# A change to a kernel

A Trainium2 kernel in Tile. Each change is traced through the code before it is run; then its result is given, and at the end why.

## The inputs

From the reference program:

~~~python
D_MODEL = 2048
BATCH = 1
SEQ = 512
DEPTH = 1
PLE_DIM = 256
ATTN_WIDTH = D_MODEL // 2
CONV_WIDTH = D_MODEL - ATTN_WIDTH
HEAD_DIM = 64
N_Q_HEADS = ATTN_WIDTH // HEAD_DIM
N_KV_HEADS = 4
GQA_GROUP = N_Q_HEADS // N_KV_HEADS
KV_WIDTH = N_KV_HEADS * HEAD_DIM
WINDOW = 128
BLOCK = 128
ROT_DIM = HEAD_DIM // 4
ROPE_THETA = 500000.0
CONV_K = 3
CONV_GROUPS = 16
EPS = 1e-6
NEG_INF = -1e30
SEG_WIDTHS = (ATTN_WIDTH, KV_WIDTH, KV_WIDTH, ATTN_WIDTH,
              CONV_WIDTH, CONV_WIDTH, CONV_WIDTH, CONV_WIDTH)
IN_WIDTH = sum(SEG_WIDTHS)
SPLITS = [int(v) for v in np.cumsum(SEG_WIDTHS)[:-1]]
kernel_name = "hymba_swa_sink_shortconv_ple"
_drawn_inputs = setup_inputs
def setup_inputs(seed: int = 0) -> dict:
    key = jax.random.key(seed)
    ks = jax.random.split(key, 16)
    f32 = jnp.float32
    nrm = lambda k, shape, scale: jax.random.normal(k, shape, f32) * scale
    return {
        "x": nrm(ks[0], (BATCH, SEQ, D_MODEL), 1.0),
        "p": nrm(ks[1], (DEPTH, BATCH, SEQ, PLE_DIM), 1.0),
        "norm_gain": 1.0 + nrm(ks[2], (DEPTH, D_MODEL), 0.02),
        "w_in": nrm(ks[3], (DEPTH, D_MODEL, IN_WIDTH), D_MODEL ** -0.5),
        "q_norm_gain": 1.0 + nrm(ks[4], (DEPTH, HEAD_DIM), 0.02),
        "k_norm_gain": 1.0 + nrm(ks[5], (DEPTH, HEAD_DIM), 0.02),
        "attn_sinks": nrm(ks[6], (DEPTH, N_Q_HEADS), 0.5),
        "conv_w": nrm(ks[7], (DEPTH, CONV_K, CONV_WIDTH), CONV_K ** -0.5),
        "w_out": nrm(ks[8], (DEPTH, D_MODEL, D_MODEL), D_MODEL ** -0.5),
        "ple_gate_norm_gain": 1.0 + nrm(ks[9], (DEPTH, D_MODEL), 0.02),
        "w_ple_gate": nrm(ks[10], (DEPTH, D_MODEL, D_MODEL), D_MODEL ** -0.5),
        "b_ple_gate": nrm(ks[11], (DEPTH, D_MODEL), 0.01),
        "w_ple_proj": nrm(ks[12], (DEPTH, PLE_DIM, D_MODEL), PLE_DIM ** -0.5),
        "ple_norm_gain": 1.0 + nrm(ks[13], (DEPTH, D_MODEL), 0.02),
    }
def setup_inputs(seed=0):
    import zlib
    import numpy as np
    out = dict(_drawn_inputs(seed))
    spreads = {}
    factors = {'norm_gain': 3.79,
     'q_norm_gain': 180.33,
     'k_norm_gain': 154.707,
     'attn_sinks': 200.0,
     'ple_gate_norm_gain': 200.0,
     'b_ple_gate': 200.0,
     'ple_norm_gain': 200.0}
    for name, (base, spread) in spreads.items():
        noise = np.random.default_rng([zlib.crc32(name.encode()), seed]).standard_normal(out[name].shape)
        drawn = base * np.exp(spread * noise) if base else spread * noise
        out[name] = __import__('jax').numpy.asarray(drawn.astype(out[name].dtype))
    for name, factor in factors.items():
        out[name] = (out[name] * factor).astype(out[name].dtype)
    return out
~~~

## The kernel

This version passes the check below.

~~~python
from contextlib import ExitStack
import numpy as np
import concourse.bass as bass
import concourse.tile as tile
from concourse import mybir
from concourse._compat import with_exitstack
F32 = mybir.dt.float32
F32R = mybir.dt.float32r
AF = mybir.ActivationFunctionType
ALU = mybir.AluOpType
P = 128
T = 512
D = 2048
KT = D // P
NB = T // P
HD = 64
NH = 16
NKV = 4
ROT = 16
EPS = 1e-6
NEG = -1e30
TQ, TK, TV, TGA, TCB, TCC, TCH, TGC = 0, 8, 10, 12, 20, 28, 36, 44
NIN = 52
def f32(ap):
    return ap.bitcast(F32)
@with_exitstack
def hymba_layer(ctx: ExitStack, tc: tile.TileContext, io):
    nc = tc.nc
    PSUM = bass.MemoryType.PSUM
    ctx.enter_context(tc.manual_schedule(engines={mybir.EngineType.PE}))
    const = ctx.enter_context(tc.tile_pool(name="const", bufs=1))
    big = ctx.enter_context(tc.tile_pool(name="big", bufs=64))
    wraw = ctx.enter_context(tc.tile_pool(name="wraw", bufs=3))
    wsp = ctx.enter_context(tc.tile_pool(name="wsp", bufs=2))
    ps_g = ctx.enter_context(tc.tile_pool(name="ps_g", bufs=2, space=PSUM))
    ps_s = ctx.enter_context(tc.tile_pool(name="ps_s", bufs=1, space=PSUM))
    ps_t = ctx.enter_context(tc.tile_pool(name="ps_t", bufs=2, space=PSUM))
    ps_o = ctx.enter_context(tc.tile_pool(name="ps_o", bufs=1, space=PSUM))
    ps_m = ctx.enter_context(tc.tile_pool(name="ps_m", bufs=1, space=PSUM))
    rowp = ctx.enter_context(tc.tile_pool(name="rowp", bufs=3))
    small = ctx.enter_context(tc.tile_pool(name="small", bufs=4))
    dram = ctx.enter_context(tc.tile_pool(name="dram", bufs=1, space=bass.MemoryType.DRAM))
    def cload(name, shape):
        t = const.tile(shape, F32, name=name)
        nc.gpsimd.dma_start(t, io[name])
        return t
    order = [TQ + i for i in range(8)]
    for i in range(8):
        order += [TCC + i, TCH + i, TCB + i]
    order += [TGA + i for i in range(8)] + [TGC + i for i in range(8)]
    jobs = [io["w_kv"][i] for i in range(8)]
    jobs += [io["w_in"][t, hf] for t in order for hf in range(2)]
    jobs += [io["w_out"][t, hf] for t in range(KT) for hf in range(2)]
    jobs += [io["w_ple_proj"][i] for i in range(4)]
    jobs += [io["w_ple_gate"][t, hf] for t in range(KT) for hf in range(2)]
    raws, splits = {}, {}
    RAW_AHEAD, SPLIT_AHEAD = 2, 1
    def want(i):
        for j in range(min(i + RAW_AHEAD + 1, len(jobs))):
            if j not in raws:
                raws[j] = wraw.tile([P, 8, P], F32, name="raw")
                nc.sync.dma_start(raws[j], jobs[j])
        for j in range(min(i + SPLIT_AHEAD + 1, len(jobs))):
            if j not in splits:
                wh = wsp.tile([P, 8, P], F32R, name="wh")
                wl = wsp.tile([P, 8, P], F32R, name="wl")
                nc.scalar.copy(wh, raws[j])
                nc.vector.tensor_tensor(wl, raws[j], f32(wh), op=ALU.subtract)
                splits[j] = (wh, wl)
        return splits[i]
    def split_tile(src, scale=None, name="s"):
        h = big.tile([P, T], F32R, tag="big", name=name + "h")
        l = big.tile([P, T], F32R, tag="big", name=name + "l")
        if scale is None:
            nc.scalar.copy(h, src)
            nc.vector.tensor_tensor(l, src, f32(h), op=ALU.subtract)
        else:
            nc.scalar.activation(h, src, AF.Copy, scale=scale)
            nc.vector.scalar_tensor_tensor(l, src, scale, f32(h), op0=ALU.mult, op1=ALU.subtract)
        return h, l
    later = []
    clock = [0]
    def at(when, fn):
        later.append((when, len(later), fn))
    def tick():
        clock[0] += 1
        for item in sorted(x for x in later if x[0] <= clock[0]):
            later.remove(item)
            item[2]()
    def flush():
        while later:
            tick()
    def mm3(ps, wh, wl, ah, al, first, last):
        nc.tensor.matmul(ps, wh, ah, start=first, stop=False)
        nc.tensor.matmul(ps, wh, al, start=False, stop=False)
        nc.tensor.matmul(ps, wl, ah, start=False, stop=last)
    job = [0]
    def next_job():
        job[0] += 1
        return want(job[0] - 1)
    def gemm_tile(acts):
        ps = ps_g.tile([P, T], F32, name="psg")
        for hf in range(2):
            wh, wl = next_job()
            for kk in range(8):
                k = hf * 8 + kk
                mm3(ps, wh[:, kk, :], wl[:, kk, :], *acts[k], k == 0, k == KT - 1)
                if kk % 2:
                    tick()
        return ps
    norm_g = const.tile([P, KT], F32, name="norm_gain")
    nc.scalar.dma_start(norm_g, io["norm_gain"])
    start = ExitStack()
    stage = start.enter_context(tc.tile_pool(name="stage", bufs=2))
    xt = []
    for k in range(KT):
        x_k = stage.tile([P, T], F32, name="x", bufs=6)
        nc.scalar.dma_start(x_k, io["x"][k])
        xt.append(x_k)
    ident = cload("ident", [P, P])
    gate_g = cload("ple_gate_norm_gain", [P, KT])
    gate_b = cload("b_ple_gate", [P, KT])
    ple_g = cload("ple_norm_gain", [P, KT])
    ind = cload("ind", [P, 2])
    qg, kg = cload("q_norm_gain", [P, 2]), cload("k_norm_gain", [P, 2])
    sink = cload("attn_sinks", [P, NH])
    convw = cload("conv_w", [P, 3, 8])
    half_neg = const.tile([P, 16], F32, name="half_neg")
    nc.gpsimd.memset(half_neg, -0.5)
    ones2 = const.tile([P, 2], F32, name="ones2")
    nc.gpsimd.memset(ones2, 1.0)
    nsink = const.tile([P, NH], F32, name="nsink")
    nc.vector.tensor_scalar(nsink, sink, -1.0, None, op0=ALU.mult)
    def rstd(src, n, width, out):
        ms = small.tile([P, 16], F32, name="ms")
        nc.vector.tensor_scalar(ms[:, :width], src, 1.0 / n, EPS, op0=ALU.mult, op1=ALU.add)
        nc.gpsimd.tensor_tensor(out, ms[:, :width], half_neg[:, :width], op=ALU.pow)
    def rstd_rows(acc, n, name):
        pm = ps_m.tile([P, T], F32, name="psm")
        for b in range(NB):
            nc.tensor.matmul(pm[:, 2 * b : 2 * b + 2], acc[:, b * P : (b + 1) * P], ones2, start=True, stop=True)
        r = const.tile([P, NB], F32, name="r_" + name)
        rstd(pm[:, 0 : 2 * NB : 2], n, NB, r)
        rb = big.tile([P, NB, P], F32, tag="big", name="rb")
        nc.vector.tensor_copy(rb, r.unsqueeze(2).broadcast_to([P, NB, P]))
        pb = ps_m.tile([P, T], F32, name="psm")
        for b in range(NB):
            nc.tensor.transpose(pb[:, b * P : (b + 1) * P], rb[:, b, :], ident)
        out = rowp.tile([P, T], F32, tag="rows", name="rows_" + name)
        nc.scalar.copy(out, pb)
        return r, out
    acc = stage.tile([P, T], F32, name="acc_x", bufs=1)
    hs = []
    kv_ps = [pool.tile([P, T], F32, name=nm) for pool, nm in ((ps_g, "psg"), (ps_t, "pst")) for _ in range(2)]
    for k in range(KT):
        if k % 2 == 0:
            wh, wl = next_job()
        hs.append(split_tile(xt[k], norm_g[:, k : k + 1], name="hs"))
        for t in range(4):
            b = (k % 2) * 4 + t
            mm3(kv_ps[t], wh[:, b, :], wl[:, b, :], *hs[k], k == 0, k == KT - 1)
        if k == 0:
            nc.scalar.activation(acc, xt[0], AF.Square)
        else:
            sq = stage.tile([P, T], F32, name="sq_x")
            nc.scalar.activation(sq, xt[k], AF.Square)
            nc.vector.tensor_tensor(acc, acc, sq, op=ALU.add)
    want(job[0])
    rx_tok, rx = rstd_rows(acc, D, "x")
    rx2 = rowp.tile([P, T], F32, tag="rows", name="rows_xx")
    nc.vector.tensor_tensor(rx2, rx, rx, op=ALU.mult)
    rx2_tok = const.tile([P, NB], F32, name="rx2_tok")
    nc.vector.tensor_tensor(rx2_tok, rx_tok, rx_tok, op=ALU.mult)
    start.close()
    mixraw = [None] * 16
    with ExitStack() as att:
        tab = att.enter_context(tc.tile_pool(name="tab", bufs=1))
        ap = att.enter_context(tc.tile_pool(name="ap", bufs=2))
        cw = att.enter_context(tc.tile_pool(name="cw", bufs=2))
        mask = tab.tile([P, 2 * P], F32, name="mask")
        nc.gpsimd.dma_start(mask, io["mask"])
        cos = tab.tile([P, T], F32, name="cos")
        sin = tab.tile([P, T], F32, name="sin")
        nc.gpsimd.dma_start(cos, io["cos"])
        nc.gpsimd.dma_start(sin, io["sin"])
        half = ROT // 2
        shuf = [i + half if i < half else i - half if i < ROT else i for i in range(32)]
        vv = tab.tile([P, NB, NKV, 2, HD], F32R, name="vv")
        nscale = tab.tile([P, NB, NH], F32, name="nscale")
        def squares(ps):
            sq = big.tile([P, T], F32, tag="big", name="sqh")
            nc.scalar.activation(sq, ps, AF.Square)
            return sq
        def head_scale(sq, out):
            pm = ps_m.tile([P, T], F32, name="psm")
            for b in range(NB):
                nc.tensor.matmul(pm[:, 2 * b : 2 * b + 2], sq[:, b * P : (b + 1) * P], ind, start=True, stop=True)
            ms = small.tile([P, NB, 2], F32, name="msh")
            sums = pm[:, : 2 * NB].rearrange("p (b h) -> p b h", h=2)
            nc.vector.tensor_tensor(ms, sums, rx2_tok.unsqueeze(2).broadcast_to([P, NB, 2]), op=ALU.mult)
            nc.vector.tensor_scalar(ms, ms, 1.0 / HD, EPS, op0=ALU.mult, op1=ALU.add)
            nc.gpsimd.tensor_tensor(ms, ms, half_neg[:, : 2 * NB].rearrange("p (b h) -> p b h", h=2), op=ALU.pow)
            nc.vector.tensor_tensor(out, ms, rx_tok.unsqueeze(2).broadcast_to([P, NB, 2]), op=ALU.mult)
        def rotate(ps, g):
            t1 = big.tile([P, T], F32, tag="big", name="rot")
            sh = cw.tile([P, T], F32, tag="cw", name="shf", bufs=4)
            nc.vector.stream_shuffle(sh, ps, shuf)
            nc.vector.scalar_tensor_tensor(t1, ps, g[:, 0:1], cos, op0=ALU.mult, op1=ALU.mult)
            nc.vector.scalar_tensor_tensor(sh, sh, g[:, 1:2], sin, op0=ALU.mult, op1=ALU.mult)
            nc.vector.tensor_tensor(t1, t1, sh, op=ALU.add)
            return t1
        khh, kll = [None] * NKV, [None] * NKV
        for t in range(2):
            ps = kv_ps[t]
            sq = squares(ps)
            kr = rotate(ps, kg)
            r = small.tile([P, NB, 2], F32, name="rk")
            def scale_k(sq=sq, r=r):
                head_scale(sq, r)
            def finish_k(t=t, kr=kr, r=r):
                rb = cw.tile([P, NB, 2, HD], F32, tag="cw", name="rkb", bufs=4)
                nc.vector.tensor_copy(rb, r.unsqueeze(3).broadcast_to([P, NB, 2, HD]))
                pb = ps_m.tile([P, T], F32, name="psm")
                for b in range(NB):
                    nc.tensor.transpose(pb[:, b * P : (b + 1) * P], rb[:, b].rearrange("p h d -> p (h d)"), ident)
                nc.vector.tensor_tensor(kr, kr, pb, op=ALU.mult)
                for hf in range(2):
                    j = 2 * t + hf
                    own, oth = slice(hf * HD, hf * HD + HD), slice((1 - hf) * HD, (1 - hf) * HD + HD)
                    khh[j] = big.tile([P, T], F32R, tag="big", name="khh")
                    kll[j] = big.tile([P, T], F32R, tag="big", name="kll")
                    nc.scalar.copy(khh[j][own], kr[own])
                    nc.scalar.copy(khh[j][oth], kr[own])
                    nc.vector.tensor_tensor(kll[j][own], kr[own], f32(khh[j][own]), op=ALU.subtract)
                    nc.vector.tensor_tensor(kll[j][oth], kr[own], f32(khh[j][own]), op=ALU.subtract)
            at(clock[0] + 1, scale_k)
            at(clock[0] + 6, finish_k)
        for t in range(2):
            vt = big.tile([P, T], F32, tag="big", name="vt")
            nc.vector.tensor_tensor(vt, kv_ps[2 + t], rx, op=ALU.mult)
            def finish_v(t=t, vt=vt):
                pb = ps_m.tile([P, T], F32, name="psm")
                for b in range(NB):
                    nc.tensor.transpose(pb[:, b * P : (b + 1) * P], vt[:, b * P : (b + 1) * P], ident)
                src = pb.rearrange("p (b j d) -> p b j d", b=NB, j=2)
                hi, lo = vv[:, :, 2 * t : 2 * t + 2, 0, :], vv[:, :, 2 * t : 2 * t + 2, 1, :]
                nc.scalar.copy(hi, src)
                nc.vector.tensor_tensor(lo, src, f32(hi), op=ALU.subtract)
            at(clock[0] + 2, finish_v)
        qst = [None] * NH
        def q_tile(t):
            ps = gemm_tile(hs)
            head_scale(squares(ps), nscale[:, :, 2 * t : 2 * t + 2])
            qr = rotate(ps, qg)
            for hf in range(2):
                own, oth = slice(hf * HD, hf * HD + HD), slice((1 - hf) * HD, (1 - hf) * HD + HD)
                st = big.tile([P, T], F32R, tag="big", name="qst")
                nc.scalar.copy(st[own], qr[own])
                nc.vector.tensor_tensor(st[oth], qr[own], f32(st[own]), op=ALU.subtract)
                qst[2 * t + hf] = st
        def q_scale(j):
            sl = nscale[:, :, 4 * j : 4 * j + 4]
            nc.vector.tensor_scalar(sl, sl, -(HD**-0.5), None, op0=ALU.mult)
        def attention(j, n, when):
            lo = 0 if n else P
            kw = 2 * P - lo
            cell = {}
            def scores():
                sc = ps_s.tile([P, 4, 2 * P], F32, name="pss")
                for r in range(4):
                    q = qst[4 * j + r][:, n * P : (n + 1) * P]
                    ks = slice(n * P + lo - P, (n + 1) * P)
                    nc.tensor.matmul(sc[:, r, lo:], q, khh[j][:, ks], start=True, stop=False)
                    nc.tensor.matmul(sc[:, r, lo:], q, kll[j][:, ks], start=False, stop=True)
                t = ap.tile([P, 4, 2 * P], F32, name="prob")
                negm = small.tile([P, 4], F32, name="negm")
                sums = small.tile([P, 4], F32, name="sums")
                sk = small.tile([P, 4], F32, name="sk")
                for r in range(4):
                    h = 4 * j + r
                    nc.vector.tensor_tensor_reduce(
                        t[:, r, lo:], sc[:, r, lo:], mask[:, lo:], nscale[:, n, h : h + 1], nsink[:, h : h + 1],
                        ALU.add, ALU.min, negm[:, r : r + 1],
                    )
                for r in range(4):
                    nc.scalar.activation(
                        t[:, r, lo:], t[:, r, lo:], AF.Exp, scale=-1.0, bias=negm[:, r : r + 1],
                        accum_out=sums[:, r : r + 1],
                    )
                nc.vector.tensor_tensor(sk, sink[:, 4 * j : 4 * j + 4], negm, op=ALU.add)
                nc.scalar.activation(sk, sk, AF.Exp)
                nc.vector.tensor_tensor(sums, sums, sk, op=ALU.add)
                nc.vector.reciprocal(sums, sums)
                for r in range(4):
                    nc.vector.tensor_scalar(t[:, r, lo:], t[:, r, lo:], sums[:, r : r + 1], None, op0=ALU.mult)
                cell["t"] = t
            def turn():
                cell["pt"] = []
                for kt in range(lo // P, 2):
                    pt_ = ps_t.tile([P, T], F32, name="pst")
                    for r in range(4):
                        nc.tensor.transpose(
                            pt_[:, r * P : (r + 1) * P], cell["t"][:, r, kt * P : (kt + 1) * P], ident
                        )
                    h = ap.tile([P, T], F32R, name="pth_a", bufs=2)
                    l = ap.tile([P, T], F32R, name="ptl_a", bufs=2)
                    nc.scalar.copy(h, pt_)
                    nc.vector.tensor_tensor(l, pt_, f32(h), op=ALU.subtract)
                    cell["pt"].append((n - 1 + kt, h, l))
            def values():
                po = ps_o.tile([P, 4, P], F32, name="pso")
                pts = cell["pt"]
                for i, (b, h, l) in enumerate(pts):
                    w = vv[:, b, j].rearrange("p s d -> p (s d)")
                    nc.tensor.matmul(po, w, h, start=i == 0, stop=False)
                    nc.tensor.matmul(po, w, l, start=False, stop=i == len(pts) - 1)
                up = cw.tile([P, 4, P], F32, tag="cw", name="up", bufs=4)
                nc.scalar.copy(up[HD:], po[HD:])
                for r in range(4):
                    m = 2 * j + r // 2
                    if mixraw[m] is None:
                        mixraw[m] = big.tile([P, T], F32, tag="big", name="attn")
                    hf = r % 2
                    nc.vector.tensor_tensor(
                        mixraw[m][hf * HD : (hf + 1) * HD, n * P : (n + 1) * P], po[:HD, r, :], up[HD:, r, :], op=ALU.add
                    )
            at(when, scores)
            at(when + 6, turn)
            at(when + 9, values)
        for t in range(8):
            q_tile(t)
            if t % 2:
                q_scale(t // 2)
        t0 = clock[0] + 4
        for u in range(NKV * NB):
            attention(u // NB, u % NB, t0 + 11 * u)
        for i in range(8):
            ps = gemm_tile(hs)
            zc = cw.tile([P, T], F32, tag="cw", name="zc", bufs=4)
            nc.vector.tensor_tensor(zc, ps, rx2, op=ALU.mult)
            ps = gemm_tile(hs)
            u = cw.tile([P, T + 2], F32, tag="u", name="u", bufs=2)
            nc.gpsimd.memset(u[:, 0:2], 0.0)
            nc.vector.tensor_tensor(u[:, 2:], ps, zc, op=ALU.mult)
            y = big.tile([P, T], F32, tag="big", name="yconv")
            nc.vector.tensor_scalar(y, u[:, 0:T], convw[:, 0, i : i + 1], None, op0=ALU.mult)
            for s in (1, 2):
                nc.vector.scalar_tensor_tensor(
                    y, u[:, s : s + T], convw[:, s, i : i + 1], y, op0=ALU.mult, op1=ALU.add
                )
            ps = gemm_tile(hs)
            nc.vector.tensor_tensor(y, ps, y, op=ALU.mult)
            nc.vector.tensor_tensor(y, y, rx, op=ALU.mult)
            mixraw[8 + i] = y
        flush()
        mix = []
        for i in range(16):
            ps = gemm_tile(hs)
            s = cw.tile([P, T], F32, tag="cw", name="gate", bufs=4)
            nc.vector.tensor_tensor(s, ps, rx, op=ALU.mult)
            nc.scalar.activation(s, s, AF.Silu)
            nc.vector.tensor_tensor(s, s, mixraw[i], op=ALU.mult)
            mix.append(split_tile(s, name="mix"))
    fin = ctx.enter_context(tc.tile_pool(name="fin", bufs=2))
    def add_square(total, src, first):
        if first:
            nc.scalar.activation(total, src, AF.Square)
        else:
            sq = fin.tile([P, T], F32, name="sq", bufs=1)
            nc.scalar.activation(sq, src, AF.Square)
            nc.vector.tensor_tensor(total, total, sq, op=ALU.add)
    sum_x2 = rowp.tile([P, T], F32, tag="rows", name="sum_x2")
    x2, x2s = [], []
    for i in range(KT):
        xr = fin.tile([P, T], F32, name="xr", bufs=1)
        nc.sync.dma_start(xr, io["x"][i])
        ps = gemm_tile(mix)
        x2.append(fin.tile([P, T], F32, name="x2", bufs=KT))
        nc.vector.tensor_tensor(x2[i], ps, xr, op=ALU.add)
        x2s.append(split_tile(x2[i], gate_g[:, i : i + 1], name="x2s"))
        add_square(sum_x2, x2[i], i == 0)
    pt = fin.tile([P, 2, T], F32, name="g", bufs=1)
    nc.sync.dma_start(pt, io["p"])
    pts = [split_tile(pt[:, k, :], name="pt") for k in range(2)]
    sum_e = rowp.tile([P, T], F32, tag="rows", name="sum_e")
    es = []
    for i in range(KT):
        if i % 4 == 0:
            wh, wl = next_job()
        ps = ps_g.tile([P, T], F32, name="psg")
        for k in range(2):
            b = (i % 4) * 2 + k
            mm3(ps, wh[:, b, :], wl[:, b, :], *pts[k], k == 0, k == 1)
        es.append(big.tile([P, T], F32, tag="big", name="e"))
        nc.scalar.copy(es[i], ps)
        add_square(sum_e, es[i], i == 0)
    rows = {}
    def norms():
        rows["x2"] = rstd_rows(sum_x2, D, "x2")[1]
        rows["e"] = rstd_rows(sum_e, D, "e")[1]
    at(clock[0] + 3, norms)
    for i in range(KT):
        ps = gemm_tile(x2s)
        nc.vector.scalar_tensor_tensor(
            es[i], es[i], ple_g[:, i : i + 1], rows["e"], op0=ALU.mult, op1=ALU.mult
        )
        g = fin.tile([P, 2, T], F32, name="g", bufs=1)[:, i % 2, :]
        parts = [slice(0, T)] if i < KT - 1 else [slice(0, T // 2), slice(T // 2, T)]
        for c in parts:
            nc.vector.tensor_tensor(g[:, c], ps[:, c], rows["x2"][:, c], op=ALU.mult)
            nc.scalar.activation(g[:, c], g[:, c], AF.Sigmoid, bias=gate_b[:, i : i + 1])
            nc.vector.tensor_tensor(g[:, c], g[:, c], es[i][:, c], op=ALU.mult)
            nc.vector.tensor_tensor(g[:, c], g[:, c], x2[i][:, c], op=ALU.add)
            nc.gpsimd.dma_start(io["out"][i][:, c], g[:, c])
def _layout(inputs):
    a = {k: np.asarray(v) for k, v in inputs.items()}
    def ktiles(w):
        k, n = w.shape
        w = w.reshape(2, k // 256, P, n // P, P).transpose(3, 0, 2, 1, 4)
        return np.ascontiguousarray(w).reshape(n // P, 2, P, k // 256, P)
    def cols(v):
        return np.ascontiguousarray(v.reshape(-1, P).T)
    half = ROT // 2
    partner = np.arange(HD)
    partner[:half], partner[half:ROT] = np.arange(half, ROT), np.arange(half)
    inv = np.power(500000.0, -np.arange(half) * 2.0 / ROT).astype(np.float32)
    ang = (np.arange(T, dtype=np.float32)[None, :] * inv[:, None]).astype(np.float64)
    cos, sin = np.ones((HD, T)), np.zeros((HD, T))
    cos[:half], cos[half:ROT] = np.cos(ang), np.cos(ang)
    sin[:half], sin[half:ROT] = -np.sin(ang), np.sin(ang)
    w_in = ktiles(a["w_in"][0])
    kv = w_in[[TK, TK + 1, TV, TV + 1]].reshape(4, 2, P, 4, 2, P).transpose(1, 3, 2, 4, 0, 5)
    qi, ki = np.arange(P)[:, None], np.arange(P)[None, :]
    wp = a["w_ple_proj"][0].reshape(2, P, 4, 4, P).transpose(2, 1, 3, 0, 4)
    return {
        "x": np.ascontiguousarray(a["x"][0].T).reshape(KT, P, T),
        "p": np.ascontiguousarray(a["p"][0, 0].T.reshape(2, P, T).transpose(1, 0, 2)),
        "w_in": w_in,
        "w_kv": np.ascontiguousarray(kv).reshape(8, P, 8, P),
        "w_out": ktiles(a["w_out"][0]),
        "w_ple_gate": ktiles(a["w_ple_gate"][0]),
        "w_ple_proj": np.ascontiguousarray(wp).reshape(4, P, 8, P),
        "norm_gain": cols(a["norm_gain"][0]),
        "ple_gate_norm_gain": cols(a["ple_gate_norm_gain"][0]),
        "b_ple_gate": cols(a["b_ple_gate"][0]),
        "ple_norm_gain": cols(a["ple_norm_gain"][0]),
        "q_norm_gain": np.stack([np.tile(a["q_norm_gain"][0], 2), np.tile(a["q_norm_gain"][0][partner], 2)], 1),
        "k_norm_gain": np.stack([np.tile(a["k_norm_gain"][0], 2), np.tile(a["k_norm_gain"][0][partner], 2)], 1),
        "attn_sinks": np.tile(a["attn_sinks"], (P, 1)),
        "conv_w": np.ascontiguousarray(a["conv_w"][0].reshape(3, 8, P).transpose(2, 0, 1)),
        "cos": np.tile(cos, (2, 1)).astype(np.float32),
        "sin": np.tile(sin, (2, 1)).astype(np.float32),
        "mask": np.concatenate([np.where(ki > qi, 0.0, NEG), np.where(ki <= qi, 0.0, NEG)], 1).astype(np.float32),
        "ident": np.eye(P, dtype=np.float32),
        "ind": (np.arange(P)[:, None] // HD == np.arange(2)[None, :]).astype(np.float32),
    }
def build(arrays):
    import concourse.bacc as bacc
    nc = bacc.Bacc("TRN2", target_bir_lowering=False, num_devices=1)
    io = {
        n: nc.dram_tensor(f"in_{n}", v.shape, mybir.dt.from_np(v.dtype), kind="ExternalInput").ap()
        for n, v in arrays.items()
    }
    io["out"] = nc.dram_tensor("out_t", (KT, P, T), F32, kind="ExternalOutput").ap()
    with tile.TileContext(nc) as tc:
        hymba_layer(tc, io)
    return nc
def kernel(**inputs):
    from concourse.bass_utils import run_bass_kernel_spmd
    arrays = _layout(inputs)
    nc = build(arrays)
    r = run_bass_kernel_spmd(nc, [{f"in_{n}": v for n, v in arrays.items()}], core_ids=[0])
    out = r.results[0]["out_t"].reshape(D, T)
    return np.ascontiguousarray(out.T).reshape(1, T, D)
~~~

## The check

Each version is built for the chip and then run in the instruction-level simulator with its race detector on. The run must end, and the outputs must be finite and agree with the reference within bounds. A version can fail by a data race, a semaphore race, a deadlock, NaN or inf, wrong values, a read of memory that it has not written, or a refusal by the build. The simulator fills memory that was never written with NaN and refuses most reads of bytes that still belong to an earlier tile. Tile gives a tile its slot at its first write; tiles of one tag take their slots in the order in which the code first writes them, while other ready work may be reordered; a deadlock over slots is found when the kernel is built.

## Change 1, to the kernel above

~~~diff
--- before.py
+++ after.py
@@ -37,7 +37,7 @@
     ps_t = ctx.enter_context(tc.tile_pool(name="ps_t", bufs=2, space=PSUM))
     ps_o = ctx.enter_context(tc.tile_pool(name="ps_o", bufs=1, space=PSUM))
     ps_m = ctx.enter_context(tc.tile_pool(name="ps_m", bufs=1, space=PSUM))
-    rowp = ctx.enter_context(tc.tile_pool(name="rowp", bufs=3))
+    rowp = ctx.enter_context(tc.tile_pool(name="rowp", bufs=4))
     small = ctx.enter_context(tc.tile_pool(name="small", bufs=4))
     dram = ctx.enter_context(tc.tile_pool(name="dram", bufs=1, space=bass.MemoryType.DRAM))
     def cload(name, shape):
@@ -50,8 +50,9 @@
     order += [TGA + i for i in range(8)] + [TGC + i for i in range(8)]
     jobs = [io["w_kv"][i] for i in range(8)]
     jobs += [io["w_in"][t, hf] for t in order for hf in range(2)]
-    jobs += [io["w_out"][t, hf] for t in range(KT) for hf in range(2)]
-    jobs += [io["w_ple_proj"][i] for i in range(4)]
+    for t in range(KT):
+        jobs += [io["w_out"][t, hf] for hf in range(2)]
+        jobs += [io["w_ple_proj"][t // 4]] if t % 4 == 3 else []
     jobs += [io["w_ple_gate"][t, hf] for t in range(KT) for hf in range(2)]
     raws, splits = {}, {}
     RAW_AHEAD, SPLIT_AHEAD = 2, 1
@@ -108,13 +109,15 @@
                 if kk % 2:
                     tick()
         return ps
+    half_neg = const.tile([P, 16], F32, name="half_neg")
+    nc.vector.memset(half_neg, -0.5)
+    warm = const.tile([P, 1], F32, name="warm")
+    nc.scalar.activation(warm, half_neg[:, :1], AF.Square)
     norm_g = const.tile([P, KT], F32, name="norm_gain")
     nc.scalar.dma_start(norm_g, io["norm_gain"])
-    start = ExitStack()
-    stage = start.enter_context(tc.tile_pool(name="stage", bufs=2))
     xt = []
     for k in range(KT):
-        x_k = stage.tile([P, T], F32, name="x", bufs=6)
+        x_k = big.tile([P, T], F32, tag="big", name="x")
         nc.scalar.dma_start(x_k, io["x"][k])
         xt.append(x_k)
     ident = cload("ident", [P, P])
@@ -125,53 +128,61 @@
     qg, kg = cload("q_norm_gain", [P, 2]), cload("k_norm_gain", [P, 2])
     sink = cload("attn_sinks", [P, NH])
     convw = cload("conv_w", [P, 3, 8])
-    half_neg = const.tile([P, 16], F32, name="half_neg")
-    nc.gpsimd.memset(half_neg, -0.5)
     ones2 = const.tile([P, 2], F32, name="ones2")
     nc.gpsimd.memset(ones2, 1.0)
     nsink = const.tile([P, NH], F32, name="nsink")
-    nc.vector.tensor_scalar(nsink, sink, -1.0, None, op0=ALU.mult)
     def rstd(src, n, width, out):
         ms = small.tile([P, 16], F32, name="ms")
         nc.vector.tensor_scalar(ms[:, :width], src, 1.0 / n, EPS, op0=ALU.mult, op1=ALU.add)
         nc.gpsimd.tensor_tensor(out, ms[:, :width], half_neg[:, :width], op=ALU.pow)
-    def rstd_rows(acc, n, name):
+    def rstd_tokens(acc, n, name):
         pm = ps_m.tile([P, T], F32, name="psm")
         for b in range(NB):
             nc.tensor.matmul(pm[:, 2 * b : 2 * b + 2], acc[:, b * P : (b + 1) * P], ones2, start=True, stop=True)
         r = const.tile([P, NB], F32, name="r_" + name)
         rstd(pm[:, 0 : 2 * NB : 2], n, NB, r)
+        return r
+    def rows_of(r, out):
         rb = big.tile([P, NB, P], F32, tag="big", name="rb")
         nc.vector.tensor_copy(rb, r.unsqueeze(2).broadcast_to([P, NB, P]))
         pb = ps_m.tile([P, T], F32, name="psm")
         for b in range(NB):
             nc.tensor.transpose(pb[:, b * P : (b + 1) * P], rb[:, b, :], ident)
-        out = rowp.tile([P, T], F32, tag="rows", name="rows_" + name)
         nc.scalar.copy(out, pb)
-        return r, out
-    acc = stage.tile([P, T], F32, name="acc_x", bufs=1)
+    acc = rowp.tile([P, T], F32, tag="rows", name="acc_x")
     hs = []
-    kv_ps = [pool.tile([P, T], F32, name=nm) for pool, nm in ((ps_g, "psg"), (ps_t, "pst")) for _ in range(2)]
+    k_ps = ps_s.tile([P, 4, 2 * P], F32, name="pss").rearrange("p (t a) b -> p t (a b)", t=2)
+    kv_ps = [k_ps[:, 0], k_ps[:, 1]] + [ps_t.tile([P, T], F32, name="pst") for _ in range(2)]
     for k in range(KT):
         if k % 2 == 0:
             wh, wl = next_job()
         hs.append(split_tile(xt[k], norm_g[:, k : k + 1], name="hs"))
-        for t in range(4):
-            b = (k % 2) * 4 + t
-            mm3(kv_ps[t], wh[:, b, :], wl[:, b, :], *hs[k], k == 0, k == KT - 1)
+        b = (k % 2) * 4
+        for i, (w, a) in enumerate(((wh, hs[k][0]), (wh, hs[k][1]), (wl, hs[k][0]))):
+            for t in range(4):
+                nc.tensor.matmul(
+                    kv_ps[t], w[:, b + t, :], a, start=k == 0 and i == 0, stop=k == KT - 1 and i == 2
+                )
         if k == 0:
             nc.scalar.activation(acc, xt[0], AF.Square)
         else:
-            sq = stage.tile([P, T], F32, name="sq_x")
+            sq = big.tile([P, T], F32, tag="big", name="sq_x")
             nc.scalar.activation(sq, xt[k], AF.Square)
             nc.vector.tensor_tensor(acc, acc, sq, op=ALU.add)
     want(job[0])
-    rx_tok, rx = rstd_rows(acc, D, "x")
+    nc.vector.tensor_scalar(nsink, sink, -1.0, None, op0=ALU.mult)
+    tok = {}
+    rx = rowp.tile([P, T], F32, tag="rows", name="rows_x")
     rx2 = rowp.tile([P, T], F32, tag="rows", name="rows_xx")
-    nc.vector.tensor_tensor(rx2, rx, rx, op=ALU.mult)
     rx2_tok = const.tile([P, NB], F32, name="rx2_tok")
-    nc.vector.tensor_tensor(rx2_tok, rx_tok, rx_tok, op=ALU.mult)
-    start.close()
+    def x_tokens():
+        tok["x"] = rstd_tokens(acc, D, "x")
+        nc.vector.tensor_tensor(rx2_tok, tok["x"], tok["x"], op=ALU.mult)
+    def x_rows():
+        rows_of(tok["x"], rx)
+        nc.vector.tensor_tensor(rx2, rx, rx, op=ALU.mult)
+    at(clock[0] + 2, x_tokens)
+    at(clock[0] + 6, x_rows)
     mixraw = [None] * 16
     with ExitStack() as att:
         tab = att.enter_context(tc.tile_pool(name="tab", bufs=1))
@@ -200,7 +211,7 @@
             nc.vector.tensor_tensor(ms, sums, rx2_tok.unsqueeze(2).broadcast_to([P, NB, 2]), op=ALU.mult)
             nc.vector.tensor_scalar(ms, ms, 1.0 / HD, EPS, op0=ALU.mult, op1=ALU.add)
             nc.gpsimd.tensor_tensor(ms, ms, half_neg[:, : 2 * NB].rearrange("p (b h) -> p b h", h=2), op=ALU.pow)
-            nc.vector.tensor_tensor(out, ms, rx_tok.unsqueeze(2).broadcast_to([P, NB, 2]), op=ALU.mult)
+            nc.vector.tensor_tensor(out, ms, tok["x"].unsqueeze(2).broadcast_to([P, NB, 2]), op=ALU.mult)
         def rotate(ps, g):
             t1 = big.tile([P, T], F32, tag="big", name="rot")
             sh = cw.tile([P, T], F32, tag="cw", name="shf", bufs=4)
@@ -233,11 +244,12 @@
                     nc.scalar.copy(khh[j][oth], kr[own])
                     nc.vector.tensor_tensor(kll[j][own], kr[own], f32(khh[j][own]), op=ALU.subtract)
                     nc.vector.tensor_tensor(kll[j][oth], kr[own], f32(khh[j][own]), op=ALU.subtract)
-            at(clock[0] + 1, scale_k)
-            at(clock[0] + 6, finish_k)
+            at(clock[0] + 7 + 2 * t, scale_k)
+            at(clock[0] + 12 + 2 * t, finish_k)
         for t in range(2):
             vt = big.tile([P, T], F32, tag="big", name="vt")
-            nc.vector.tensor_tensor(vt, kv_ps[2 + t], rx, op=ALU.mult)
+            def scale_v(t=t, vt=vt):
+                nc.vector.tensor_tensor(vt, kv_ps[2 + t], rx, op=ALU.mult)
             def finish_v(t=t, vt=vt):
                 pb = ps_m.tile([P, T], F32, name="psm")
                 for b in range(NB):
@@ -246,11 +258,17 @@
                 hi, lo = vv[:, :, 2 * t : 2 * t + 2, 0, :], vv[:, :, 2 * t : 2 * t + 2, 1, :]
                 nc.scalar.copy(hi, src)
                 nc.vector.tensor_tensor(lo, src, f32(hi), op=ALU.subtract)
-            at(clock[0] + 2, finish_v)
+            at(clock[0] + 8 + t, scale_v)
+            at(clock[0] + 16 + 2 * t, finish_v)
         qst = [None] * NH
         def q_tile(t):
             ps = gemm_tile(hs)
-            head_scale(squares(ps), nscale[:, :, 2 * t : 2 * t + 2])
+            sq = squares(ps)
+            def scale_q():
+                head_scale(sq, nscale[:, :, 2 * t : 2 * t + 2])
+                if t % 2:
+                    q_scale(t // 2)
+            at(clock[0] + 3, scale_q)
             qr = rotate(ps, qg)
             for hf in range(2):
                 own, oth = slice(hf * HD, hf * HD + HD), slice((1 - hf) * HD, (1 - hf) * HD + HD)
@@ -329,9 +347,7 @@
             at(when + 9, values)
         for t in range(8):
             q_tile(t)
-            if t % 2:
-                q_scale(t // 2)
-        t0 = clock[0] + 4
+        t0 = clock[0] + 6
         for u in range(NKV * NB):
             attention(u // NB, u % NB, t0 + 11 * u)
         for i in range(8):
@@ -369,8 +385,24 @@
             sq = fin.tile([P, T], F32, name="sq", bufs=1)
             nc.scalar.activation(sq, src, AF.Square)
             nc.vector.tensor_tensor(total, total, sq, op=ALU.add)
+    pt = fin.tile([P, 2, T], F32, name="g", bufs=1)
+    nc.sync.dma_start(pt, io["p"])
+    pts = [split_tile(pt[:, k, :], name="pt") for k in range(2)]
     sum_x2 = rowp.tile([P, T], F32, tag="rows", name="sum_x2")
-    x2, x2s = [], []
+    sum_e = rowp.tile([P, T], F32, tag="rows", name="sum_e")
+    x2, x2s, es = [], [], []
+    def e_tile(i):
+        if i % 4 == 0:
+            cell["w"] = next_job()
+        wh, wl = cell["w"]
+        ps = ps_o.tile([P, T], F32, name="pso")
+        for k in range(2):
+            b = (i % 4) * 2 + k
+            mm3(ps, wh[:, b, :], wl[:, b, :], *pts[k], k == 0, k == 1)
+        es.append(big.tile([P, T], F32, tag="big", name="e"))
+        nc.scalar.copy(es[i], ps)
+        add_square(sum_e, es[i], i == 0)
+    cell = {}
     for i in range(KT):
         xr = fin.tile([P, T], F32, name="xr", bufs=1)
         nc.sync.dma_start(xr, io["x"][i])
@@ -379,26 +411,18 @@
         nc.vector.tensor_tensor(x2[i], ps, xr, op=ALU.add)
         x2s.append(split_tile(x2[i], gate_g[:, i : i + 1], name="x2s"))
         add_square(sum_x2, x2[i], i == 0)
-    pt = fin.tile([P, 2, T], F32, name="g", bufs=1)
-    nc.sync.dma_start(pt, io["p"])
-    pts = [split_tile(pt[:, k, :], name="pt") for k in range(2)]
-    sum_e = rowp.tile([P, T], F32, tag="rows", name="sum_e")
-    es = []
-    for i in range(KT):
-        if i % 4 == 0:
-            wh, wl = next_job()
-        ps = ps_g.tile([P, T], F32, name="psg")
-        for k in range(2):
-            b = (i % 4) * 2 + k
-            mm3(ps, wh[:, b, :], wl[:, b, :], *pts[k], k == 0, k == 1)
-        es.append(big.tile([P, T], F32, tag="big", name="e"))
-        nc.scalar.copy(es[i], ps)
-        add_square(sum_e, es[i], i == 0)
-    rows = {}
-    def norms():
-        rows["x2"] = rstd_rows(sum_x2, D, "x2")[1]
-        rows["e"] = rstd_rows(sum_e, D, "e")[1]
-    at(clock[0] + 3, norms)
+        if i % 4 == 3:
+            for k in range(i - 3, i + 1):
+                e_tile(k)
+    rows = {n: rowp.tile([P, T], F32, tag="rows", name="rows_" + n) for n in ("x2", "e")}
+    def fin_tokens():
+        tok["x2"] = rstd_tokens(sum_x2, D, "x2")
+        tok["e"] = rstd_tokens(sum_e, D, "e")
+    def fin_rows():
+        rows_of(tok["x2"], rows["x2"])
+        rows_of(tok["e"], rows["e"])
+    at(clock[0] + 3, fin_tokens)
+    at(clock[0] + 7, fin_rows)
     for i in range(KT):
         ps = gemm_tile(x2s)
         nc.vector.scalar_tensor_tensor(
~~~

### Trace

1. The diff, hunk by hunk.
   - `rowp` goes from 3 to 4 slots of 2048 bytes.
   - `jobs` puts one `w_ple_proj` job after every fourth pair of `w_out` jobs.
   - `half_neg` moves to VectorE, and a `warm` tile is written.
   - The `x` tiles and `sq_x` move from `stage` to tag `big`; `stage` is gone.
   - `rstd_rows` becomes `rstd_tokens` and `rows_of`; `acc` moves to tag `rows`.
   - K accumulators move to the two banks of `pss`; V ones stay in `pst`. The matmul order becomes term by term.
   - `x_tokens`, `x_rows`, `scale_k`, `finish_k`, `scale_v`, `finish_v` and `scale_q` become clocked closures, and `t0` moves by 2.
   - `p` is loaded and split before the output projection. `e_tile` writes `pso` and a `big` tile, four at a time after every fourth `w_out` tile.
   - The final norms are split into ticks 3 and 7.

2. Does SBUF still fit? Outer pools: `big` 131072, `wraw` 12288, `wsp` 16384, `rowp` 8192, total 167936. The `att` pools: `tab` 13568, `ap` 16384, `cw` 8192 + 4112, total 42256. `const` is 1156 and `small` 704. The sum is 212052 bytes. The Trainium skill's SBUF page gives 224 KiB less 16 KiB, about 212992. Rounding small tiles to 32 bytes gives about 212480, still below. The `fin` phase holds 40960 instead of 42256. Space closes narrowly.

3. Do jobs match consumption? `w_out` tiles 0 to 3 take 8 jobs, then `e_tile(0)` takes `w_ple_proj[0]` because `0 % 4 == 0`; `e_tile(1)` to `e_tile(3)` reuse `cell["w"]`. After tile 7 comes projection 1, and after tile 15 projection 3. The two sequences agree. The next `want` requests splits only one job ahead, so `wsp` with two slots still holds the current pair.

4. Are the K accumulators legal? `pss` is 4 × 256 × 4 = 4096 bytes, two banks. The rearranged view is [P, 2, 512], so each half fills one bank. `start` is true only for `k == 0 and i == 0`, once per `t`, in four different banks. The PSUM page's rule, that a first matmul clears only its own bank's bits over the quadrants written, closes this. Pools still total 2+2+2+1+1 = 8 banks.

5. Is a deferred value read before it is written? The clock is 0 after the K/V phase. Tick 2 sets `tok["x"]` and `rx2_tok`; tick 6 sets `rx`; tick 7 is the first `scale_k`; tick 8 reads `rx` in `scale_v`. `finish_k` at 12 and 14 follows scales at 7 and 9. `finish_v` at 16 and 18 follows 8 and 9. The first `scale_q` falls at 8 + 3 = 11, the last at 64 + 3 = 67, with `q_scale(3)` inside it. Attention begins at 70. `q_scale` is defined before any gemm ticks. Closures bind `t` by default argument or by parameter. All of these orders hold.

6. Does tag `rows` run out? First writes are `acc_x`, `rows_x`, `rows_xx`, `sum_x2`, `sum_e`, `rows_x2`, `rows_e`. When `sum_e` is written, `acc_x` is finished with. The last two need `rx` and `rx2`, both dead after the gates. Four slots suffice.

7. Does tag `big` hold in the first phase? 16 `x`, 32 `hs` and 15 `sq_x` are 63 even with nothing freed, and `x` tiles are free after their squares. During convolution: 32 `hs`, 16 `qst`, 8 `khh`/`kll`, two `attn` and one `yconv` make 59 before group 0 retires. Tick 39 ends the first group's scores and frees six. This phase has room.

8. Does it hold in the gates? Each trip consumes one `mixraw` and makes two `mix` tiles. At the last trip there are 32 `hs` + 32 `mix` = 64, exactly the pool. The `hs` tiles are freed after that gemm, leaving 32 `mix`.

9. Does it hold in the output projection? Every `gemm_tile(mix)` reads all `acts[k]`, so no `mix` tile is released before gemm 15. `pts` adds 4, alive until `e_tile(15)`. Each trip adds two `x2s`, alive into the gate gemms. Each `e_tile` adds one `e`, alive until the final loop.
   - After i = 3: 32 + 4 + 8 + 4 = 48.
   - After i = 7: 32 + 4 + 16 + 8 = 60.
   - After i = 8: 62. After i = 9: 64.
   - At i = 10 the two `x2s` tiles find no slot.
   The passing code had 32 + 32 = 64 here, with `pts` and `e` made only afterwards.

10. Can it merely wait? Release needs gemm 15. Gemm 11 can still run, since `nc.vector.tensor_tensor(x2[i], ps, xr, op=ALU.add)` writes `fin` memory and frees `psg`. Then PE, held to program order by `manual_schedule`, reaches `e_tile(8)` to `e_tile(11)`. `e_tile(8)` fills `pso`, whose pool has one slot. Its reader is `nc.scalar.copy(es[i], ps)`, and `es[8]` needs a `big` slot behind `x2s[10]` and `x2s[11]` in tag order. `e_tile(9)` needs `pso` freed by that copy. So PE stops before gemm 12, while the slot awaits gemm 15.

11. Does reordering on other engines escape it? All 64 holders are needed by PE work later than `e_tile(9)`, or by consumers after the loop: `mix` by gemms 12 to 15, `pts` by later `e_tile` calls, `x2s` by gate gemms, `e` by the final products. No reader can retire a slot. The cycle stands on any schedule.

12. Weighing: space, job order, banks and closures close. The slot cycle in `big` through one-slot `pso` is certain, and it is found when the kernel is built. The forecast is a deadlock.

Verdict before the run: it deadlocks (chance of passing: 3 in 100).

### Result

The version deadlocked.

~~~text
DeadlockException: Deadlock detected!
Tile x2sh_5788 (needed by I-5790, InstActivation from kernel.py::79) is waiting for a slot of tag 'big' of pool 'big' (bufs=64); all of that tag's slots are held by e_5198, e_5208, e_5220, e_5232, e_5538, e_5550, e_5562, e_5574, mixh_3842, mixh_3911, mixh_3980, mixh_4049, mixh_4118, mixh_4187, mixh_4256, mixh_4325, mixh_4394, mixh_4463, mixh_4532, mixh_4601, mixh_4670, mixh_4739, mixh_4808, mixh_4877, mixl_3843, mixl_3912, mixl_3981, mixl_4050, mixl_4119, mixl_4188, mixl_4257, mixl_4326, mixl_4395, mixl_4464, mixl_4533, mixl_4602, mixl_4671, mixl_4740, mixl_4809, mixl_4878, pth_4889, pth_4893, [cut]
Tile wh_5926 (needed by I-5928, InstTensorCopy from kernel.py::68) is waiting for a slot of tag 'wh' (without tag= or offset=, a tile's tag is its name) of pool 'wsp' (bufs=2); all of that tag's slots are held by wh_5830, wh_5869.
Tile pso_5885 (needed by I-5886, InstMatmult from kernel.py::95) is waiting for a slot of tag 'pso' (without tag= or offset=, a tile's tag is its name) of pool 'ps_o' (bufs=1); all of that tag's slots are held by pso_5873.
Tile xr_5993 (needed by I-5994, InstDMACopy from kernel.py::408) is waiting for a slot of tag 'xr' (without tag= or offset=, a tile's tag is its name) of pool 'fin' (bufs=1); all of that tag's slots are held by xr_5921.
Tile raw_5996 (needed by I-5997, InstDMACopy from kernel.py::63) is waiting for a slot of tag 'raw' (without tag= or offset=, a tile's tag is its name) of pool 'wraw' (bufs=3); all of that tag's slots are held by raw_5867, raw_5924, raw_5954.
If the tiles on a line above must be live at the same time, raise bufs= for their tag or give some of them another tag.
  line 495, in kernel: nc = build(arrays)
  line 489, in build: with tile.TileContext(nc) as tc:
~~~

## Trying a fix

Steps 9 to 11 found it: `x2sh_5788` is the first tile of trip 10, waiting in `big` (64 slots), and `pso_5885` waits behind `pso_5873`. The list is cut after `pth_4893`. A repair must place every `e` tile before `x2s` exhausts the pool.

~~~diff
--- before.py
+++ after.py
@@ -53,5 +53,5 @@
     for t in range(KT):
         jobs += [io["w_out"][t, hf] for hf in range(2)]
-        jobs += [io["w_ple_proj"][t // 4]] if t % 4 == 3 else []
+        jobs += [io["w_ple_proj"][t]] if t < 4 else []
     jobs += [io["w_ple_gate"][t, hf] for t in range(KT) for hf in range(2)]
     raws, splits = {}, {}
@@ -412,6 +412,6 @@
         x2s.append(split_tile(x2[i], gate_g[:, i : i + 1], name="x2s"))
         add_square(sum_x2, x2[i], i == 0)
-        if i % 4 == 3:
-            for k in range(i - 3, i + 1):
+        if i < 4:
+            for k in range(4 * i, 4 * i + 4):
                 e_tile(k)
     rows = {n: rowp.tile([P, T], F32, tag="rows", name="rows_" + n) for n in ("x2", "e")}
~~~

After trips 0 to 3 `big` holds 42, 48, 54 and 60; then `pts` dies, leaving 56. Trip 7 reaches 64. Later `x2s` tiles wait for gemm 15, but no PE work before it needs them: the `x2[i]` add frees `psg` and `xr`. Afterwards 16 `e` and 32 `x2s` make 48, plus two `rb`. Jobs match consumption, and no byte is added. The remaining risk is a fault in the gate phase that the deadlock hid. Chance of passing: 88 in 100.

The patched version passed the check.

The run confirms that the build ends and that the outputs agree; it was not run on a chip. The patch cures the fault. It gives up the even spread of `e_tile` groups over the 16 trips, keeping them in trips 0 to 3. In the try, "must place every `e` tile before" is false: `e` tiles made after gemm 15, as in the passing kernel, fit too.

## Why change 1 failed

A tile that waits for a slot holds back every later first write of its tag. It may wait only if nothing that the release needs, here the PE work up to and including gemm 15, depends on it or on a tile queued behind it. This follows from the stated slot order and from `manual_schedule` on PE. Before the change, `pts` and `es` came after the projection loop, behind gemm 15, which retires `mix`.

On a chip. The build stops while the instructions are being ordered, so no program exists and nothing reaches a chip.

The trace in hindsight. The forecast was right. Steps 9 and 10 decided it: the pool is full before trip 10, and PE stops at the second `e_tile` of the third group.

Step 1 is false in that `scale_k`, `finish_k` and `finish_v` "become clocked closures": they were clocked before the change, and only their ticks move.

Step 7 is loose in "Tick 39": it holds only when counted from the start of the convolution at 64. On the clock of step 5 the last scores of group 0 run at 70 + 33 = 103.

Step 8 is false in "32 `hs` + 32 `mix` = 64": before the last split there are 32 + 30 and one `mixraw` tile, 63, and the last pair follows the gemm that retires `hs`.

Step 9 is false in "The passing code had 32 + 32 = 64": 32 + 30 = 62 are held until gemm 15 retires `mix`.

The deadlock left open the values that the closures of step 5 would give; the patched version keeps those closures, and its outputs agree with the reference.

To carry over. When small products are interleaved into a loop whose every gemm reads all input tiles, add the new long-lived tiles to those inputs trip by trip. Then check whether PE work up to the gemm that frees those inputs needs a tile that waits in that tag, or a PSUM slot that only a write into such a tile would free.
